# A change to a kernel

A Trainium2 kernel in raw Bass. Each change is traced through the code before it is run; then its result is given, and at the end why.

## The inputs

From the reference program:

~~~python
D_MODEL = 1024
BATCH = 1
SEQ = 128
DEPTH = 2
DEC_BATCH = 1
DEC_SEQ = 512
PAST_LEN = 128
GRID_W = 64
N_MIXERS = 2
N_MLA = (DEPTH + 1) // 2
N_CONV = DEPTH // 2
N_HEADS = 8
Q_LORA = 512
KV_LORA = 256
QK_NOPE = 128
QK_ROPE = 64
QK_DIM = QK_NOPE + QK_ROPE
V_DIM = 128
ROPE_THETA = 10000.0
CONV_WIDTH = 31
CONV_PAD = (CONV_WIDTH - 1) // 2
D_FF = ((8 * D_MODEL // 3 + 255) // 256) * 256
Q_BLOCK = 128
EPS = 1e-6
kernel_name = "hybrid_mla_conformer_diffusion_step"
_drawn_inputs = setup_inputs
def setup_inputs(seed: int = 0) -> dict:
    key = jax.random.key(seed)
    ks = iter(jax.random.split(key, 64))
    f32 = jnp.float32
    def w(shape, fan_in, mult=1.0):
        return jax.random.normal(next(ks), shape, f32) * (mult * fan_in ** -0.5)
    def gain(shape):
        return 1.0 + 0.02 * jax.random.normal(next(ks), shape, f32)
    def bias(shape):
        return 0.01 * jax.random.normal(next(ks), shape, f32)
    D = D_MODEL
    return {
        "x_prompt": jax.random.normal(next(ks), (BATCH, SEQ, D), f32),
        "x_sample": jax.random.normal(next(ks), (DEC_BATCH, DEC_SEQ, D), f32),
        "cache_ckv": jax.random.normal(next(ks), (DEC_BATCH, N_MLA, PAST_LEN, KV_LORA), f32),
        "cache_kpe": jax.random.normal(next(ks), (DEC_BATCH, N_MLA, PAST_LEN, QK_ROPE), f32),
        "c": jax.random.normal(next(ks), (DEC_BATCH, D), f32),
        "c_ctx": jax.random.normal(next(ks), (D,), f32),
        "w_mod": w((DEPTH, D, 6 * D), D, 0.5),
        "b_mod": bias((DEPTH, 6 * D)),
        "norm_mix": gain((DEPTH, D)),
        "norm_ffn": gain((DEPTH, D)),
        "mla_w_dq": w((N_MLA, D, Q_LORA), D),
        "mla_q_norm": gain((N_MLA, Q_LORA)),
        "mla_w_uq": w((N_MLA, Q_LORA, N_HEADS * QK_DIM), Q_LORA),
        "mla_w_dkv": w((N_MLA, D, KV_LORA + QK_ROPE), D),
        "mla_kv_norm": gain((N_MLA, KV_LORA)),
        "mla_w_ukv": w((N_MLA, KV_LORA, N_HEADS * (QK_NOPE + V_DIM)), KV_LORA),
        "mla_q_hnorm": gain((N_MLA, QK_DIM)),
        "mla_k_hnorm": gain((N_MLA, QK_DIM)),
        "mla_w_o": w((N_MLA, N_HEADS * V_DIM, D), N_HEADS * V_DIM),
        "conv_w_pw1": w((N_CONV, D, 2 * D), D),
        "conv_b_pw1": bias((N_CONV, 2 * D)),
        "conv_w_dw": w((N_CONV, CONV_WIDTH, D), CONV_WIDTH),
        "conv_b_dw": bias((N_CONV, D)),
        "conv_ln_g": gain((N_CONV, D)),
        "conv_ln_b": bias((N_CONV, D)),
        "conv_w_pw2": w((N_CONV, D, D), D),
        "conv_b_pw2": bias((N_CONV, D)),
        "ffn_w_gate": w((DEPTH, D, D_FF), D),
        "ffn_w_up": w((DEPTH, D, D_FF), D),
        "ffn_w_down": w((DEPTH, D_FF, D), D_FF),
    }
def setup_inputs(seed=0):
    import zlib
    import numpy as np
    out = dict(_drawn_inputs(seed))
    spreads = {}
    factors = {'cache_ckv': 6.065,
     'cache_kpe': 8.0,
     'b_mod': 4.171,
     'norm_mix': 2.968,
     'norm_ffn': 6.611,
     'mla_q_norm': 8.0,
     'mla_kv_norm': 2.949,
     'mla_q_hnorm': 8.0,
     'mla_k_hnorm': 8.0,
     'conv_b_pw1': 64.0,
     'conv_b_dw': 52.423,
     'conv_ln_g': 64.0,
     'conv_ln_b': 64.0,
     'conv_b_pw2': 64.0}
    for name, (base, spread) in spreads.items():
        noise = np.random.default_rng([zlib.crc32(name.encode()), seed]).standard_normal(out[name].shape)
        drawn = base * np.exp(spread * noise) if base else spread * noise
        out[name] = __import__('jax').numpy.asarray(drawn.astype(out[name].dtype))
    for name, factor in factors.items():
        out[name] = (out[name] * factor).astype(out[name].dtype)
    return out
~~~

## The kernel

This version passes the check below. Parts that the changes do not touch are left out, as marked.

~~~python
from contextlib import ExitStack
import numpy as np
import concourse.bass as bass
from concourse import mybir
P = 128
F32 = mybir.dt.float32
F32R = mybir.dt.float32r
I32 = mybir.dt.int32
ALU = mybir.AluOpType
ACT = mybir.ActivationFunctionType
CTX, LAT = 128, 512
TOK = CTX + LAT
# ... lines 13 to 15 left out
KT = D // P
HALF = TOK // 2
# ... lines 18 to 23 left out
TAPS, PAD = 31, 15
# ... lines 25 to 27 left out
RUN = CTX + PAD + LAT
GPW = RUN + 2 * PAD + 3
PE_TAPS = (11, 11, 11, 11, 11, 11, 13, 18)
TAP0 = tuple(sum(PE_TAPS[:i]) for i in range(KT))
CHALF = (RUN + 1) // 2
DIAG_SLOTS = 15
QT = TOK // P
NKT = KEYS // P
DOWN_K = (8, 8, 6)
# ... lines 37 to 42 stand in the diff
PSEGS = ((0, 0, CTX, 0, 0), (0, CTX, HALF, CTX, 1), (1, 0, HALF, HALF, 1))
CSEGS = ((0, 0, CTX, 0), (0, CTX + PAD, CHALF, CTX), (1, 0, RUN - CHALF, CHALF - PAD))
V1 = {"b_mod": 0, "norm_mix": 96, "norm_ffn": 112}
V2, NV2 = {}, 0
for _n, _w in (("q_norm", 4), ("kv_norm", 2), ("b_pw1", 16), ("b_dw", 8), ("ln_g", 8), ("ln_b", 8),
               ("b_pw2", 8), ("c", 8), ("c_ctx", 8), ("gq", 1), ("gk", 1), ("gq_pe", 1), ("gk_pe", 1)):
    V2[_n] = NV2
# ... lines 50 to 63 left out
            rot[b + i, b + q + i] = 1.0
    return (np.concatenate([cos, cos]).astype(np.float32), np.concatenate([sin, sin]).astype(np.float32), rot)
COLG = 32
GROUPS = P // COLG
# ... lines 68 to 75 stand in the diff
HOLD = 12
LAST_DOWN = (1, len(DOWN_K) - 1)
Y_GROUPS = ((0, 4), (4, 7), (7, 8))
def tile_order():
    o = ["vec"] + [("x", k) for k in range(KT)]
    norm = lambda n: [("stat", n), ("rb", n)]
    o += [("stat", "mix0"), ("rb", "mix0"), "late", "mrow", "mods"]
    o += [("dq", m) for m in range(QLT)]
    o += [("dkv", 0), ("stat", "cq"), ("dkv", 1), ("rb", "cq"), ("dkv", 2), ("stat", "ck")]
# ... lines 85 to 99 left out
    def ffn(l):
        r = [("stat", f"ffn{l}"), ("gate", l, 0), ("rb", f"ffn{l}"), ("gate", l, 1), ("up", l, 0), ("up", l, 1)]
        for step, (kind, a, _) in enumerate(ffn_steps()):
            mh = [("mh", step - 1)] if l == 0 and step else []
            if kind == "pair":
                r += [("gate", l, a), ("gate", l, a + 1), *mh, ("up", l, a), ("up", l, a + 1)] if a else []
            else:
                r += [("down", l, a, 0), *mh]
# ... lines 108 to 114 stand in the diff
    o += ["mu"] + norm("ln") + [("pw2", m) for m in range(KT)] + ffn(1)
    o += [("y", KT - 1)]
    return {n: i for i, n in enumerate(o)}
def ffn_steps():
# ... lines 119 to 126 left out
def program(nc, x_prompt, x_sample, cache_ckv, cache_kpe, c, c_ctx, w_mod, b_mod, norm_mix, norm_ffn,
# ... lines 128 to 134 left out
    with ctx:
        base = (nc.sbuf_base + 63) // 64 * 64
# ... lines 137 to 141 left out
        def sb(name, shape, at, dt=F32):
            return nc.alloc_sbuf_tensor_at(name, shape, dt, offset=at)
        R_X, R_HH, R_HL = region(KT * TOK * 4), region(KT * HW * 4), region(KT * HW * 4)
        R_HID = region(2 * HID_SLOTS * TOK * 4)
        R_RAW, R_WH, R_WL = region(2 * UNIT * 4), region(2 * UNIT * 4), region(2 * UNIT * 4)
        R_MOD = region(2 * 1024 * 4)
        R_T = [region(TOK * 4) for _ in range(8)]
# ... lines 149 to 166 left out
        SQ = [sb(f"SQ{i}", [P, TOK], R_T[i]) for i in range(2)]
        TMP = [sb(f"TMP{i}", [P, TOK], R_T[2 + i]) for i in range(2)]
        ACTV = [sb(f"ACTV{i}", [P, TOK], R_T[4 + i]) for i in range(2)]
# ... lines 170 to 172 left out
        RSTD = sb("RSTD", [P, TOK], R_T[7])
# ... lines 174 to 204 left out
        OL = sb("OL", [P, HEADS, TOK], R_HID + 20480, F32R)
# ... lines 206 to 210 left out
        PTCH = sb("PTCH", [P, CTX], R_T[0] + 4096, F32R)
        PTCL = sb("PTCL", [P, CTX], R_T[0] + 4608, F32R)
        DIAGN = sb("DIAGN", [P, QT, P], R_T[4])
        DIAGK = [sb(f"DIAGK{t}", [P, P], R_RAW + 1536 * 4 + (t // 4) * UNIT * 4 + (t % 4) * P * 4) for t in range(NKT)]
# ... lines 215 to 225 stand in the diff
        SH = sb("SH", [P, KT, TOK], R_HID, F32R)
        SL = sb("SL", [P, KT, TOK], R_HID + KT * TOK * 4, F32R)
        YROWS = sb("YROWS", [P, QT, D], R_HH)
        def small(name, shape, dt=F32):
# ... lines 230 to 238 left out
        VT2 = small("VT2", [P, NV2])
        WTAP = small("WTAP", [P, KT, TAPS])
        SC = small("SC", [P, KT, COLG])
        PICK = small("PICK", [P, 2])
        MODV = small("MODV", [P, 2, 2, 48])
# ... lines 244 to 246 left out
        BIAS0 = small("BIAS0", [P, 2, 2])
# ... lines 248 to 260 left out
        def sem(name):
            if name not in sems:
                sems[name] = ctx.enter_context(nc.semaphore(name))
            return sems[name]
        mm_done = sem("mm_done")
# ... lines 266 to 271 left out
        def tile2(name):
            s = T[name] % 4
            return PS[:, 2 * s:2 * s + 2, :]
        def free_of(name):
            return tile_read[T[name] % 4]
        def filled(eng, name):
            eng.wait_ge(mm_done, T[name] + 1)
        def was_read(eng, name):
            eng.wait_ge(free_of(name), T[name] // 4 + 1)
# ... lines 281 to 293 left out
        def row2(ap):
            return ap.rearrange("p (b t) -> p b t", b=2)
        def cols(w, c0, n=256):
# ... lines 297 to 333 left out
        U = {u[0]: i for i, u in enumerate(units)}
# ... lines 335 to 450 left out
        def _(pe):
# ... lines 452 to 475 left out
            def unscaled(name, w, a, wait, between, used=None):
                ps = begin(name)
                o = [ps[:, 0, 0:HALF], ps[:, 1, 0:SHIFTS]]
                for k in range(KT):
                    wait(k)
                    wa = a + k * 256
                    ins = split3(o, w[0][:, wa:wa + P], w[1][:, wa:wa + P],
                                 [(HH[:, k, 0:HALF], HL[:, k, 0:HALF]), (HH[:, k, HALF:HALF + SHIFTS], HL[:, k, HALF:HALF + SHIFTS])],
                                 k == 0, k == KT - 1)
                    if used is not None and k < KT - 1:
                        ins.then_inc(used, 1)
                    between(k)
                ins.then_inc(mm_done, 1)
# ... lines 489 to 523 left out
            def stat(n, before=0, after=0):
                ps = begin(("stat", n))
                hold_clock(ps, before)
                pe.wait_ge(sem("sq_added"), NORMS[n])
                for t in range(QT):
                    ins = mm(ps[:, 0, t:t + 1], SUM[:, t * P:(t + 1) * P], ONES[:, 0:1], start=True, stop=True)
                ins.then_inc(mm_done, 1)
                hold_clock(ps, after)
                return ps
# ... lines 533 to 535 left out
                    pe.wait_ge(sem("diag_ready"), first + t + 1)
# ... lines 537 to 747 left out
            def g_wait(n):
                return lambda k: pe.wait_ge(sem("g_ready"), KT * FIRST[n] + k + 1)
            def ffn(l):
                n = f"ffn{l}"
                w = unit_begin(("gate", l, 0))
                unscaled(("gate", l, 0), w, 0, g_wait(n), lambda k: stat(n) if k == 3 else None)
                unscaled(("gate", l, 1), w, P, g_wait(n), lambda k: spread(("rb", n), diagn, DIAGS[n]) if k == RB_STEP else None,
                         sem("g_used"))
                for step, (kind, a, f0) in enumerate(ffn_steps()):
                    part = None
                    if kind == "pair":
                        for g in ("gate", "up"):
# ... lines 760 to 762 left out
                            if a == 0:
                                pair([(g, l, 0), (g, l, 1)], w, HH, HL, h_wait(APPLY[f"ffn{l}"]))
                                continue
                            for j in range(2):
# ... lines 767 to 769 left out
                                product((g, l, a + j), w, j * P, KT, 256, HH, HL, between=part if g == "up" and j == 0 else None).then_inc(mm_done, 1)
                    else:
                        pe.wait_ge(sem("hid_ready"), FT * l + f0 + DOWN_K[a])
                        for m in range(0, KT, 2):
                            w = unit_begin(("down", l, a, m))
                            for j in range(2):
# ... lines 776 to 779 left out
                                for k in range(DOWN_K[a]):
# ... lines 781 to 785 left out
                                    if summing and k < DOWN_K[a] - 1:
                                        half_sum(pm, step - 1, k)
# ... lines 788 to 790 left out
            def output_rows(k):
                ps = begin(("y", k))
                was_read(pe, ("down", *LAST_DOWN, k))
                for t in range(QT):
# ... lines 795 to 806 stand in the diff
                pe.wait_ge(sem("gp_lo"), i + 1)
                for j in range(PE_TAPS[i]):
                    n = TAP0[i] + j
                    pe.wait_ge(sem("tap_lo"), n + 1)
                    ins = split3(halves(ps, CHALF), TDH[:, n % DIAG_SLOTS, :], TDL[:, n % DIAG_SLOTS, :],
                                 [(GPH[i % 2][:, j + b * CHALF:j + (b + 1) * CHALF], GPL[i % 2][:, j + b * CHALF:j + (b + 1) * CHALF])
                                  for b in range(2)], j == 0, j == PE_TAPS[i] - 1)
                    if j < PE_TAPS[i] - 1:
                        ins.then_inc(sem("tap_used"), 1)
                ins.then_inc(mm_done, 1)
# ... lines 817 to 824 stand in the diff
                    conv(0)
                    continue
                for j, n in enumerate(("a", "b")):
                    product((n, i), w, j * P, KT, 256, HH, HL).then_inc(mm_done, 1)
# ... lines 829 to 859 left out
        def _(act):
# ... lines 861 to 863 left out
            def round_units(upto):
                while n_hi[0] <= min(upto, len(units) - 1):
                    u = n_hi[0]
                    act.wait_ge(raw_landed[u % 2], landed[u])
                    if u >= 2:
                        filled(act, unit_last[u - 2])
                    n = units[u][1]
                    A(WH[:, u % 2, 0:n], RAW[:, u % 2, 0:n], ACT.Copy).then_inc(hi_done, 1)
                    n_hi[0] += 1
            def square(norm, m, src, tiles=KT):
# ... lines 874 to 877 left out
                dst = SQ[m % 2][:] if len(src.shape) == 2 else row2(SQ[m % 2][:])
                A(dst, src, ACT.Square).then_inc(sem("sq_made"), 1)
            def spread_copy(name, dst, n):
                filled(act, name)
# ... lines 882 to 887 stand in the diff
                    if norm in FIRST:
                        if k < KT - 1:
                            act.wait_ge(sem("g_used"), (KT - 1) * FIRST[norm] + k + 1)
                        else:
                            filled(act, ("b", 0) if norm == "mix1" else ("gate", l, 1))
                    for a, b, s in SEGS:
                        ins = A(HH[:, k, a:b], SCALED[k % 3][:, a:b], ACT.Identity,
                                bias=MODV[:, l, s, 24 * half + k:24 * half + k + 1])
                    ins.then_inc(sem("part_hi"), 1)
                    if between is not None:
                        between(k)
            def gained(norm, m, l, half):
                if m == 0:
                    A(HH[:, :, TOK:TOK + 2], MODV[:, l, :, 24 * half:24 * half + KT].rearrange("p s k -> p k s"),
                      ACT.Copy).then_inc(sem("shift_hi"), 1)
# ... lines 903 to 909 left out
            A(SC[:, :, 0], VT2[:, V2["c_ctx"]:V2["c_ctx"] + KT], ACT.Silu).then_inc(sem("sc_ready"), 1)
            A(SC[:, :, 1], VT2[:, V2["c"]:V2["c"] + KT], ACT.Silu).then_inc(sem("sc_ready"), 1)
# ... lines 912 to 917 left out
            A(CKH[:, :, CTX:CTX + PAST], ps[:, 1, 0:KVL].rearrange("p (j t) -> p j t", j=KVT), ACT.Copy).then_inc(sem("cache_hi"), 1)
            round_units(0)
            filled(act, "mrow")
            A(MROW[:], tile2("mrow")[:, 0, :], ACT.Copy).then_inc(free_of("mrow"), 1)
            apply("mix0", 0, 0)
            for m in range(QLT):
# ... lines 924 to 927 left out
                A(row2(CQRAW[:, m, :]), tile2(("dq", m))[:, :, 0:HALF], ACT.Copy).then_inc(free_of(("dq", m)), 1)
            round_units(U[("dkv", 0)] + 1)
            for m in range(KVT):
                filled(act, ("dkv", m))
                square("ck", m, tile2(("dkv", m))[:, :, 0:HALF], KVT)
                A(row2(CKRAW[:, m, :]), tile2(("dkv", m))[:, :, 0:HALF], ACT.Copy).then_inc(free_of(("dkv", m)), 1)
            spread_copy(("rb", "cq"), RSTD, QT)
            round_units(U[("dkv", 2)] + 1)
            for m in range(QLT):
                act.wait_ge(sem("cq_t"), m + 1)
                A(CQH[:, m, :], TMP[m % 2][:], ACT.Copy).then_inc(sem("cq_hi"), 1)
# ... lines 939 to 943 left out
            ins.then_inc(free_of(n), 1)
# ... lines 945 to 947 left out
            def queries(h):
# ... lines 949 to 954 left out
                A(row2(QSQ[:]), tile2(n)[:, :, 0:HALF], ACT.Square).then_inc(sem("qn_hi"), 1)
                if h % 2 == 0:
                    n = ("pe", h)
                    filled(act, n)
                    A(row2(PESQ[:]), tile2(n)[:, :, 0:HALF], ACT.Square).then_inc(sem("pe_sq"), 1)
            def keys(h):
# ... lines 961 to 964 left out
                A(k2(KNH[:]), tile2(n)[:, :, 0:KEYS // 2], ACT.Copy).then_inc(sem("kn_hi"), 1)
                if h % 2 == 0:
                    act.wait_ge(sem("q_rotated"), h // 2 + 1)
                    A(QPH[:], PEG[:], ACT.Copy).then_inc(sem("qp_hi"), 1)
            def values(h):
                n = ("v", h)
                filled(act, n)
                A(VH[:].rearrange("p (b j) v -> p b (j v)", b=2), tile2(n)[:, :, 0:3 * P], ACT.Copy).then_inc(sem("v_hi"), 1)
            def round_output(k):
                was_read(act, ("o", k, 2))
                A(OH[:, k, :], O[:, k, :], ACT.Copy).then_inc(sem("o_hi"), 1)
            queries(0)
            spread_copy(("rb", "ck"), RSTD, QT)
            for m in range(KVT):
                act.wait_ge(sem("ck_t"), m + 1)
                A(CKH[:, m, 0:CTX], CKRAW[:, m, 0:CTX], ACT.Copy)
                A(CKH[:, m, CTX + PAST:KEYS], CKRAW[:, m, CTX:TOK], ACT.Copy).then_inc(sem("ck_hi"), 1)
            act.wait_ge(sem("kp_rotated"), 1)
            A(KPH[:], KPSQ[:], ACT.Copy).then_inc(sem("kp_hi"), 1)
            keys(0)
            filled(act, "ctxout")
            A(CKOUT[:], tile2("ctxout")[:, 0, 0:KVL + ROPE], ACT.Copy).then_inc(free_of("ctxout"), 1)
            values(0)
            spread_copy(("rk", 0), RK, NKT)
            for h in range(HEADS):
# ... lines 990 to 996 left out
                for t in range(QT):
                    n = ("pt", h, t)
                    filled(act, n)
                    if t == 0:
                        A(PTCH[:], tile2(n)[:, 0, 0:P], ACT.Copy).then_inc(sem("pt_hi"), 1)
# ... lines 1002 to 1013 left out
                if h < N_ROWS:
                    filled(act, ("ma", h))
                    A(MROWA[:], tile2(("ma", h))[:, 0, :], ACT.Copy).then_inc(free_of(("ma", h)), 1)
                for g in range(3):
# ... lines 1018 to 1020 left out
                    A(O[:, h, a:b], tile2(n)[:, 0, 0:b - a], ACT.Copy).then_inc(free_of(n), 1)
# ... lines 1022 to 1026 left out
            for m in range(KT):
                if m % 2 == 0:
                    round_units(U[("wo", m)] + 1)
# ... lines 1030 to 1032 left out
            def half_scale(l, steps):
                for i in range(n_bg[0], n_bg[0] + steps * (l == 0)):
                    act.wait_ge(sem("bgw_first"), i + 1)
                    w = BGW[i % BG_SLOTS][:]
                    A(w, w, ACT.Copy, scale=SC[:, i % KT, 1:2]).then_inc(sem("bgw_scaled"), 1)
# ... lines 1038 to 1058 stand in the diff
                            if a >= 2:
                                was_read(act, ("up", l, a + j - 2))
                            A(row2(ACTV[j][:]), tile2(n)[:, :, 0:HALF], ACT.Silu).then_inc(free_of(n), 1)
                        round_units(U[("up", l, a)] + 1)
                        half_scale(l, 2)
                        for j in range(2):
                            was_read(act, ("up", l, a + j))
                            A(HIDH[:, (a + j) % HID_SLOTS, :], TMP[j][:], ACT.Copy).then_inc(sem("hid_hi"), 1)
                            half_scale(l, 2)
                    else:
                        for m in range(KT):
                            if m % 2 == 0:
                                round_units(U[("down", l, a, m)] + 1)
# ... lines 1072 to 1077 stand in the diff
                                output_copy(m - 1)
            def output_copy(k):
                n = ("y", k)
                filled(act, n)
                for bank, t, e in ((0, 0, 3), (1, 3, QT)):
# ... lines 1083 to 1089 stand in the diff
                    n = TAP0[i] + j
                    if n >= DIAG_SLOTS:
                        tap_done(act, n - DIAG_SLOTS)
# ... lines 1093 to 1106 stand in the diff
                    act.wait_ge(sem("gated_first"), 1)
                else:
                    was_read(act, ("a", i))
                A(GPH[i % 2][:], GP[i % 2][:], ACT.Copy).then_inc(sem("gp_hi"), 1)
            for i in range(KT):
                n = ("b", i)
                if i:
# ... lines 1114 to 1117 left out
                    A(row2(ACTV[i % 2][:]), tile2(n)[:, :, 0:HALF], ACT.Sigmoid, bias=VT2[:, c0:c0 + 1]).then_inc(free_of(n), 1)
# ... lines 1119 to 1129 left out
            for k in range(KT):
# ... lines 1131 to 1134 left out
                A(ACTV[k % 2][:], SCALED[k % 3][:], ACT.Silu, bias=VT2[:, c0:c0 + 1]).then_inc(sem("swish"), 1)
                act.wait_ge(sem("swish"), k + 1)
                A(SH[:, k, :], ACTV[k % 2][:], ACT.Copy).then_inc(sem("part_hi"), 1)
# ... lines 1138 to 1146 left out
        def _(dve):
            V = nc.vector
            n_lo, n_add, n_chain, n_t, n_part, n_bg = [0], [0], [0], [0], [0], [0]
            def link(ins):
                n_chain[0] += 1
                ins.then_inc(sem("dve_chain"), 1)
                dve.wait_ge(sem("dve_chain"), n_chain[0])
            def split_units(upto):
                while n_lo[0] <= min(upto, len(units) - 1):
                    u = n_lo[0]
                    dve.wait_ge(hi_done, u + 1)
                    n = units[u][1]
                    V.tensor_tensor(WL[:, u % 2, 0:n], RAW[:, u % 2, 0:n], WH[:, u % 2, 0:n].bitcast(F32),
                                    ALU.subtract).then_inc(lo_done, 1)
                    n_lo[0] += 1
            def add_sum(m, a, b):
                if n_add[0] and m > 1:
                    dve.wait_ge(sem("sq_added"), n_add[0])
                V.tensor_tensor(SUM[:], a if m == 1 else SUM[:], b, ALU.add).then_inc(sem("sq_added"), 1)
                n_add[0] += 1
            def add_square(norm, m, tiles=KT):
                base = SQ_BASE[norm]
                dve.wait_ge(sem("sq_made"), base + m + 1)
# ... lines 1170 to 1180 left out
            def norm(n, dim):
                filled(dve, ("stat", n))
                s = ("stat", n)
                V.tensor_scalar(RS[:, 0, 0:QT], tile2(s)[:, 0, 0:QT], 1.0 / dim, EPS, ALU.mult, ALU.add).then_inc(free_of(s), 1)
                was_read(dve, s)
                inverse_root()
            def inverse_root():
                rsqrt(QT)
                for t in range(QT):
                    V.tensor_scalar(DIAGN[:, t, :], EYE[:], RS[:, 1, t:t + 1], None, ALU.mult).then_inc(sem("diag_ready"), 1)
            def first_chunk(ch):
                src = tile2("mods")[:, 0, :].rearrange("p (i g c) -> p g i c", i=4, g=GROUPS)[:, 2 * ch:2 * ch + 2]
# ... lines 1193 to 1196 left out
            def mod_read_chunk(n, ch, t0, tiles):
                l, j = divmod(ch, 6)
                filled(dve, n)
                src = tile2(n)[:, 0, 0:2 * tiles].rearrange("p (k s) -> p k s", s=2)
# ... lines 1201 to 1204 left out
                ins.then_inc(free_of(n), 1)
# ... lines 1206 to 1215 left out
            def half_steps(l, steps):
                for i in range(n_bg[0], n_bg[0] + steps * (l == 0)):
                    j, k = divmod(i, KT)
                    if k == 0 and j >= 2:
                        filled(dve, ("mh", j - 2))
                    dve.wait_ge(bgw_landed[i % BG_SLOTS], 16 * (i // BG_SLOTS + 1))
                    if k:
                        dve.wait_ge(sem("bgw_first"), i)
                    acc, w, c = BGACC[j % 2][:, 0, :], BGW[i % BG_SLOTS][:], SC[:, k, 0:1]
                    if k == 0:
                        ins = V.tensor_scalar(acc, w, c, None, ALU.mult)
                    else:
                        ins = V.scalar_tensor_tensor(out=acc, in0=w, scalar=c, in1=acc, op0=ALU.mult, op1=ALU.add)
                    ins.then_inc(sem("bgw_first"), 1)
                n_bg[0] += steps * (l == 0)
            def mod_half(j):
                mod_read_chunk(("mh", j), FIRST_BG + j // 2, 4 * (j % 2), 4)
            def gain_low(norm, m, l, half):
                if m == 0:
                    dve.wait_ge(sem("shift_hi"), FIRST[norm] + 1)
                    V.tensor_tensor(HL[:, :, TOK:TOK + 2], MODV[:, l, :, 24 * half:24 * half + KT].rearrange("p s k -> p k s"),
                                    HH[:, :, TOK:TOK + 2].bitcast(F32), ALU.subtract)
                dve.wait_ge(sem("g_hi"), KT * FIRST[norm] + m + 1)
                for a, b, s in SEGS:
# ... lines 1240 to 1254 stand in the diff
                    if k >= 3:
                        dve.wait_ge(sem("h_ready"), KT * APPLY[norm_name] + k - 2)
                    for a, b, s in SEGS:
                        ins = V.scalar_tensor_tensor(out=SCALED[k % 3][:, a:b], in0=X[:, k, a:b], scalar=GAIN[:, l, half, s, k:k + 1],
                                                     in1=RSTD[:, a:b], op0=ALU.mult, op1=ALU.mult)
                    ins.then_inc(sem("t_ready"), 1)
                    n_t[0] += 1
                scale(0)
                for k in range(KT):
                    if k + 1 < KT:
                        scale(k + 1)
                    n_part[0] += 1
                    dve.wait_ge(sem("t_ready"), n_t[0] - (k + 1 < KT))
                    dve.wait_ge(sem("part_hi"), n_part[0])
                    for a, b, s in SEGS:
                        ins = V.scalar_tensor_tensor(out=HL[:, k, a:b], in0=SCALED[k % 3][:, a:b],
                                                     scalar=MODV[:, l, s, 24 * half + k:24 * half + k + 1],
                                                     in1=HH[:, k, a:b].bitcast(F32), op0=ALU.add, op1=ALU.subtract)
                    ins.then_inc(sem("h_ready"), 1)
                    if midway is not None and k == MIDWAY:
                        midway()
            def residual(n, m, l, which):
# ... lines 1277 to 1281 left out
                ins.then_inc(free_of(n), 1)
# ... lines 1283 to 1285 left out
            V.tensor_reduce(out=PICK[:], in_=EYE[:].rearrange("p (g c) -> p c g", g=GROUPS)[:, 0:2, :],
                            op=ALU.add, axis=mybir.AxisListType.X).then_inc(sem("pick_made"), 1)
# ... lines 1288 to 1290 left out
            V.tensor_copy(VT2[:], ps[:, 0, P:P + NV2]).then_inc(free_of("vec"), 1)
            for k in range(KT):
# ... lines 1293 to 1295 left out
                V.tensor_copy(X[:, k, 3 * P:TOK], tile2(n)[:, 1, 0:2 * P]).then_inc(free_of(n), 1)
# ... lines 1297 to 1308 left out
            V.tensor_copy(KPRAW[:, CTX:CTX + PAST], ps[:, 1, KVL:KVL + P]).then_inc(free_of("late"), 1)
# ... lines 1310 to 1312 left out
            first_chunk(1).then_inc(free_of("mods"), 1)
# ... lines 1314 to 1329 left out
            def query_scale(m):
# ... lines 1331 to 1333 left out
                V.scalar_tensor_tensor(out=TMP[m % 2][:], in0=CQRAW[:, m, :], scalar=g, in1=RSTD[:],
                                       op0=ALU.mult, op1=ALU.mult).then_inc(sem("cq_t"), 1)
            query_scale(0)
            for m in range(QLT):
# ... lines 1338 to 1341 left out
                V.tensor_tensor(CQL[:, m, :], TMP[m % 2][:], CQH[:, m, :].bitcast(F32), ALU.subtract).then_inc(sem("cq_ready"), 1)
            dve.wait_ge(sem("cq_ready"), QLT)
            norm("ck", KVL)
            def queries(h):
# ... lines 1346 to 1348 left out
                V.scalar_tensor_tensor(out=row2(QNL[:]), in0=tile2(n)[:, :, 0:HALF], scalar=GQK[:, 0:1],
                                       in1=row2(QNH[:]).bitcast(F32), op0=ALU.mult, op1=ALU.subtract).then_inc(free_of(n), 1)
                if h % 2 == 0:
                    n = ("pe", h)
                    dve.wait_ge(sem("pe_sq"), h // 2 + 1)
                    V.tensor_scalar(row2(PEG[:]), tile2(n)[:, :, 0:HALF], VT2[:, V2["gq_pe"]:V2["gq_pe"] + 1], None,
                                    ALU.mult).then_inc(free_of(n), 1)
# ... lines 1356 to 1374 left out
            def head_norm(h):
# ... lines 1376 to 1378 left out
                V.tensor_tensor(HST[:, QT:QT + NKT], tile2(n)[:, 0, QT:QT + NKT], KPSS[:], ALU.add).then_inc(free_of(n), 1)
# ... lines 1380 to 1383 left out
                for t in range(NKT):
                    V.tensor_scalar(DIAGK[t][:], EYE[:], RS[:, 1, QT + t:QT + t + 1], None, ALU.mult).then_inc(sem("diag_ready"), 1)
            def values(h):
# ... lines 1387 to 1389 left out
                V.tensor_tensor(v2(VL[:]), tile2(n)[:, :, 0:3 * P], v2(VH[:]).bitcast(F32), ALU.subtract).then_inc(free_of(n), 1)
            def split_output(k):
                dve.wait_ge(sem("o_hi"), k + 1)
                V.tensor_tensor(OL[:, k, :], O[:, k, :], OH[:, k, :].bitcast(F32), ALU.subtract).then_inc(sem("o_split"), 1)
            queries(0)
            was_read(dve, ("rb", "ck"))
            for m in range(KVT):
                g = VT2[:, V2["kv_norm"] + m:V2["kv_norm"] + m + 1]
                V.scalar_tensor_tensor(out=CKRAW[:, m, :], in0=CKRAW[:, m, :], scalar=g, in1=RSTD[:],
                                       op0=ALU.mult, op1=ALU.mult).then_inc(sem("ck_t"), 1)
            for m in range(KVT):
# ... lines 1401 to 1403 left out
                V.tensor_tensor(CKL[:, m, CTX + PAST:KEYS], CKRAW[:, m, CTX:TOK], CKH[:, m, CTX + PAST:KEYS].bitcast(F32),
                                ALU.subtract).then_inc(sem("ck_ready"), 1)
            filled(dve, "kpstat")
            V.tensor_copy(KPSS[:], tile2("kpstat")[:, 0, 0:NKT]).then_inc(free_of("kpstat"), 1)
            was_read(dve, "kpstat")
            V.tensor_scalar(KPSQ[:], KPRAW[:], VT2[:, V2["gk_pe"]:V2["gk_pe"] + 1], None, ALU.mult).then_inc(sem("kpg_ready"), 1)
# ... lines 1410 to 1412 left out
            V.tensor_tensor(ROPET[:], tile2("kprot")[:, 0, :], SIN[:], ALU.mult).then_inc(free_of("kprot"), 1)
# ... lines 1414 to 1416 left out
            V.tensor_tensor(late, late, ROPET[:], ALU.add).then_inc(sem("kp_rotated"), 1)
            dve.wait_ge(sem("kp_rotated"), 1)
            dve.wait_ge(sem("kp_hi"), 1)
            V.tensor_tensor(KPL[:], KPSQ[:], KPH[:].bitcast(F32), ALU.subtract).then_inc(sem("kp_ready"), 1)
# ... lines 1421 to 1424 left out
            for h in range(HEADS):
                was_read(dve, ("rk", h))
                def peak(t):
# ... lines 1428 to 1433 left out
                    V.tensor_tensor_reduce(out=o, in0=i0, in1=i1, scale=1.0, scalar=-3.0e38, op0=ALU.mult, op1=ALU.max,
                                           accum_out=MAX8[:, t:t + 1]).then_inc(free_of(n), 1)
                    was_read(dve, n)
                    V.scalar_tensor_tensor(out=NB8[:, t:t + 1], in0=MAX8[:, t:t + 1], scalar=-1.0, in1=RQ[h % 2][:, t:t + 1],
                                           op0=ALU.mult, op1=ALU.mult).then_inc(sem("nb_ready"), 1)
                def normalise(t):
# ... lines 1440 to 1442 left out
                    V.tensor_scalar(p, p, REC8[:, t:t + 1], None, ALU.mult).then_inc(sem("prob_ready"), 1)
# ... lines 1444 to 1450 left out
                for t in range(QT):
                    n = ("pt", h, t)
                    dve.wait_ge(sem("pt_hi"), QT * h + t + 1)
                    if t == 0:
                        V.tensor_tensor(PTCL[:], tile2(n)[:, 0, 0:P], PTCH[:].bitcast(F32), ALU.subtract).then_inc(free_of(n), 1)
                    else:
# ... lines 1457 to 1461 left out
                        ins.then_inc(free_of(n), 1)
# ... lines 1463 to 1466 left out
                else:
                    split_units(U[("wo", 0)])
# ... lines 1469 to 1472 left out
                if h + 1 < HEADS:
                    values(h + 1)
            filled(dve, ("o", HEADS - 1, 2))
            split_output(HEADS - 1)
# ... lines 1477 to 1504 stand in the diff
                        half_steps(l, 2)
                        split_units(U[("up", l, a)] + 1)
                        half_steps(l, 2)
                        if l == 0 and step:
                            mod_half(step - 1)
                        for j in range(2):
                            n = ("up", l, a + j)
                            if a == 0:
                                dve.wait_ge(sem("first_act"), FIRST_ACTS[l] + j + 1)
                            else:
                                was_read(dve, ("gate", l, a + j))
                            filled(dve, n)
                            V.tensor_tensor(row2(TMP[j][:]), tile2(n)[:, :, 0:HALF], row2(ACTV[j][:]), ALU.mult).then_inc(free_of(n), 1)
                            half_steps(l, 2)
                        for j in range(2):
                            was_read(dve, ("up", l, a + j))
                            dve.wait_ge(sem("hid_hi"), FT * l + a + j + 1)
                            V.tensor_tensor(HIDL[:, (a + j) % HID_SLOTS, :], TMP[j][:], HIDH[:, (a + j) % HID_SLOTS, :].bitcast(F32),
                                            ALU.subtract).then_inc(sem("hid_ready"), 1)
# ... lines 1524 to 1547 stand in the diff
                else:
                    was_read(dve, ("b", i))
                    n = ("a", i)
                    filled(dve, n)
                    if i >= 2:
                        filled(dve, ("cv", i - 2))
                    for bank, a, b, t, s in PSEGS:
                        to = t + PAD if s == 0 else t + 2 * PAD
                        ins = V.scalar_tensor_tensor(out=GP[i % 2][:, to:to + b - a], in0=tile2(n)[:, bank, a:b],
                                                     scalar=VT2[:, V2["b_pw1"] + i:V2["b_pw1"] + i + 1],
                                                     in1=ACTV[i % 2][:, t:t + b - a], op0=ALU.add, op1=ALU.mult)
                    ins.then_inc(free_of(n), 1)
# ... lines 1560 to 1563 left out
                V.tensor_tensor(GPL[i % 2][:], GP[i % 2][:], GPH[i % 2][:].bitcast(F32), ALU.subtract).then_inc(sem("gp_lo"), 1)
# ... lines 1565 to 1574 left out
            def joined(i):
# ... lines 1576 to 1580 left out
                ins.then_inc(free_of(n), 1)
# ... lines 1582 to 1598 left out
            for i in range(KT):
                V.scalar_tensor_tensor(out=row2(Y[:, i, :]), in0=tile2("mu")[:, :, 0:HALF], scalar=-1.0 / D,
                                       in1=row2(Y[:, i, :]), op0=ALU.mult, op1=ALU.add).then_inc(sem("y_centred"), 1)
            V.tensor_copy(MAX8[:, 0:1], tile2("mu")[:, 0, 0:1]).then_inc(free_of("mu"), 1)
            filled(dve, ("stat", "ln"))
            V.tensor_reduce(out=LNSS[:], in_=tile2(("stat", "ln"))[:, 0, 0:QT * KT // 2].rearrange("p (t k) -> p t k", k=KT // 2),
                            op=ALU.add, axis=mybir.AxisListType.X).then_inc(free_of(("stat", "ln")), 1)
# ... lines 1606 to 1609 left out
            def ln_scale(k):
                V.scalar_tensor_tensor(out=SCALED[k % 3][:], in0=Y[:, k, :], scalar=VT2[:, V2["ln_g"] + k:V2["ln_g"] + k + 1],
                                       in1=RSTD[:], op0=ALU.mult, op1=ALU.mult).then_inc(sem("t_ready"), 1)
            ln_scale(0)
            for k in range(KT):
# ... lines 1615 to 1620 left out
                V.tensor_tensor(SL[:, k, :], ACTV[k % 2][:], SH[:, k, :].bitcast(F32), ALU.subtract).then_inc(sem("h_ready"), 1)
# ... lines 1622 to 1647 left out
~~~

## The check

Each version is built for the chip and then run in the instruction-level simulator with its race detector on. The run must end, and the outputs must be finite and agree with the reference within bounds. A version can fail by a data race, a semaphore race, a deadlock, NaN or inf, wrong values, a read of memory that it has not written, or a refusal by the build. The simulator fills memory that was never written with NaN and refuses most reads of bytes that still belong to an earlier tile.

## Change 1, to the kernel above

~~~diff
--- before.py
+++ after.py
@@ -37,6 +37,7 @@
 HW = TOK + 4
 SHIFTS = HALF + 2
 FIRST_ACTS = (0, 3)
+FIRST_SCALED = (0, 4)
 HID_SLOTS = 10
 UNIT = 2048
 SEGS = ((0, CTX, 0), (CTX, TOK, 1))
@@ -68,8 +69,9 @@
 N_ROWS = 6
 ROW_SLOTS = 4
 MOD_SLOTS = KT
-RB_STEP = 1
-MIDWAY = 5
+RB_STEP = 0
+GLU_RB_STEP = 2
+MIDWAY = 4
 FIRST_BG = 5
 N_HALF = 2 * (12 - FIRST_BG)
 BG_SLOTS = 6
@@ -108,7 +110,7 @@
                 for m in range(1, KT):
                     r += [("down", l, a, m)] + ([("y", m - 1)] if (l, a) == LAST_DOWN else [])
         return r
-    o += ffn(0) + [("stat", "mix1"), ("a", 0), ("mh", N_HALF - 1), ("rb", "mix1"), ("b", 0)]
+    o += ffn(0) + [("stat", "mix1"), ("mh", N_HALF - 1), ("a", 0), ("rb", "mix1"), ("b", 0)]
     for i in range(1, KT):
         o += [("a", i), ("b", i), ("cv", i - 1)]
     o += [("cv", KT - 1)]
@@ -215,11 +217,11 @@
         ROWS = sb("ROWS", [P, P], R_PE + 3072)
         ROWS2 = sb("ROWS2", [NV2, P], R_PE + 3584)
         GP = [sb(f"GP{i}", [P, GPW], R_HID + 20480 + 2752 * i) for i in range(2)]
-        GPH = [sb(f"GPH{i}", [P, GPW], R_HID + 25984 + 2752 * i, F32R) for i in range(2)]
-        GPL = [sb(f"GPL{i}", [P, GPW], R_HID + 31488 + 2752 * i, F32R) for i in range(2)]
-        YACC = [sb(f"YACC{i}", [P, RUN], R_HID + 36992 + 2688 * i) for i in range(2)]
-        WTH = sb("WTH", [P, KT, TAPS], R_HID + 42368, F32R)
-        WTL = sb("WTL", [P, KT, TAPS], R_HID + 43392)
+        WTH = sb("WTH", [P, KT, TAPS], R_HID + 30720, F32R)
+        WTL = sb("WTL", [P, KT, TAPS], R_HID + 31744)
+        GPH = [sb(f"GPH{i}", [P, GPW], R_HID + 32768 + 2752 * i, F32R) for i in range(2)]
+        GPL = [sb(f"GPL{i}", [P, GPW], R_HID + 38272 + 2752 * i, F32R) for i in range(2)]
+        YACC = [sb(f"YACC{i}", [P, RUN], R_HID + 43776 + 2688 * i) for i in range(2)]
         TDH = sb("TDH", [P, DIAG_SLOTS, P], R_P, F32R)
         TDL = sb("TDL", [P, DIAG_SLOTS, P], R_P + DIAG_SLOTS * P * 4, F32R)
         Y = sb("Y", [P, KT, TOK], R_HID)
@@ -795,12 +797,15 @@
                     ins = tr(ps[:, t // 3, (t % 3) * P:(t % 3 + 1) * P], X[:, k, t * P:(t + 1) * P], EYE[:])
                 ins.then_inc(mm_done, 1)
             ffn(0)
-            def last_rows(k):
-                if k == 0:
+            def glu_sums(k):
+                if k == 3:
+                    stat("mix1")
+                if k == 5:
                     ps = half_begin(N_HALF - 1)
                     for c in range(4):
                         half_sum(ps, N_HALF - 1, c)
-                if k == RB_STEP:
+            def glu_root(k):
+                if k == GLU_RB_STEP:
                     spread(("rb", "mix1"), diagn, DIAGS["mix1"])
             def conv(i):
                 ps = begin(("cv", i))
@@ -817,8 +822,8 @@
             for i in range(KT):
                 w = unit_begin(("glu", i))
                 if i == 0:
-                    unscaled(("a", 0), w, 0, g_wait("mix1"), lambda k: stat("mix1") if k == 3 else None)
-                    unscaled(("b", 0), w, P, g_wait("mix1"), last_rows, sem("g_used"))
+                    unscaled(("a", 0), w, 0, g_wait("mix1"), glu_sums)
+                    unscaled(("b", 0), w, P, g_wait("mix1"), glu_root, sem("g_used"))
                     continue
                 if i == 1:
                     pair([("a", 1), ("b", 1)], w, HH, HL, h_wait(APPLY["mix1"]))
@@ -882,6 +887,15 @@
                 ps = tile2(name)
                 A(dst[:, 0:3 * P], ps[:, 0, 0:3 * P], ACT.Copy)
                 A(dst[:, 3 * P:n * P], ps[:, 1, 0:(n - 3) * P], ACT.Copy).then_inc(free_of(name), 1)
+            def first_copy(n, dst, j, base=None):
+                filled(act, n)
+                A(row2(dst[:]), tile2(n)[:, :, 0:HALF], ACT.Copy)
+                cols = tile2(n)[:, 1, HALF:SHIFTS]
+                if base is None:
+                    ins = A(BIAS0[:, j, :], cols, ACT.Copy)
+                else:
+                    ins = A(BIAS0[:, j, :], cols, ACT.Identity, bias=VT2[:, base:base + 1])
+                ins.then_inc(free_of(n), 1)
             def apply(norm, l, half, between=None):
                 for k in range(KT):
                     act.wait_ge(sem("t_ready"), KT * APPLY[norm] + k + 1)
@@ -1038,21 +1052,23 @@
                 n_bg[0] += steps * (l == 0)
             def first_gates(l):
                 for j in range(2):
-                    was_read(act, ("gate", l, j))
+                    act.wait_ge(sem("first_scaled"), FIRST_SCALED[l] + j + 1)
                     for a, b, s in SEGS:
                         ins = A(ACTV[j][:, a:b], ACTV[j][:, a:b], ACT.Silu, bias=BIAS0[:, j, s:s + 1])
                     ins.then_inc(sem("first_act"), 1)
             def ffn(l):
                 n = f"ffn{l}"
                 round_units(U[("up", l, 0)])
+                first_copy(("gate", l, 0), ACTV[0], 0)
                 spread_copy(("rb", n), RSTD, QT)
-                apply(n, l, 1)
+                apply(n, l, 1, lambda k: first_copy(("gate", l, 1), ACTV[1], 1) if k == 2 else None)
+                round_units(U[("up", l, 0)] + 1)
                 for kind, a, f0 in ffn_steps():
                     if kind == "pair":
                         round_units(U[("gate", l, a)] + 1)
-                        half_scale(l, 2)
                         if a == 0:
                             first_gates(l)
+                        half_scale(l, 2)
                         for j in range(2 if a else 0):
                             n = ("gate", l, a + j)
                             filled(act, n)
@@ -1072,6 +1088,8 @@
                             if l == 0 and a == len(DOWN_K) - 1:
                                 was_read(act, ("down", l, a, m))
                                 square("mix1", m, X[:, m, :])
+                                if m == KT - 2:
+                                    A(WTH[:], WTAP[:], ACT.Copy).then_inc(sem("wth_ready"), 1)
                                 gained("mix1", m, 1, 0)
                             half_scale(l, 1)
                             if (l, a) == LAST_DOWN and m:
@@ -1083,7 +1101,6 @@
                     ins = A(YROWS[:, t:e, k * P:(k + 1) * P], tile2(n)[:, bank, 0:(e - t) * P].rearrange("p (t c) -> p t c", c=P), ACT.Copy)
                 ins.then_inc(free_of(n), 1)
             ffn(0)
-            A(WTH[:], WTAP[:], ACT.Copy).then_inc(sem("wth_ready"), 1)
             round_units(U[("glu", 1)])
             def tap_diagonals(i, first=0, end=TAPS):
                 for j in range(first, min(end, PE_TAPS[i])):
@@ -1093,14 +1110,19 @@
                     A(TDH[:, n % DIAG_SLOTS, :], EYE[:], ACT.Copy, scale=WTH[:, i, j:j + 1].bitcast(F32))
                     A(TDL[:, n % DIAG_SLOTS, :], EYE[:], ACT.Copy, scale=WTL[:, i, j:j + 1]).then_inc(sem("tap_lo"), 1)
             def first_gate(k):
-                tap_diagonals(0, 2 * k, 2 * k + 2)
-                if k == MIDWAY:
-                    was_read(act, ("b", 0))
+                tap_diagonals(0, k + 4, k + 5)
+                if k == 1:
+                    first_copy(("b", 0), ACTV[0], 1, V2["b_pw1"] + KT)
+                if k == MIDWAY + 1:
+                    act.wait_ge(sem("first_scaled"), FIRST_SCALED[0] + 3)
                     for a, b, s in SEGS:
                         ins = A(ACTV[0][:, a:b], ACTV[0][:, a:b], ACT.Sigmoid, bias=BIAS0[:, 1, s:s + 1])
                     ins.then_inc(sem("first_act"), 1)
+            act.wait_ge(sem("taps_split"), 1)
+            filled(act, ("mh", N_HALF - 1))
+            tap_diagonals(0, 0, 4)
+            first_copy(("a", 0), SQ[1], 0, V2["b_pw1"])
             spread_copy(("rb", "mix1"), RSTD, QT)
-            act.wait_ge(sem("taps_split"), 1)
             apply("mix1", 1, 0, first_gate)
             def gated(i):
                 if i == 0:
@@ -1240,15 +1262,9 @@
                     ins = V.scalar_tensor_tensor(out=HL[:, m, a:b], in0=X[:, m, a:b], scalar=GAIN[:, l, half, s, m:m + 1],
                                                  in1=HH[:, m, a:b].bitcast(F32), op0=ALU.mult, op1=ALU.subtract)
                 ins.then_inc(sem("g_ready"), 1)
-            def scaled_first(n, dst, j, base):
-                filled(dve, n)
-                V.tensor_tensor(row2(dst[:]), tile2(n)[:, :, 0:HALF], row2(RSTD[:]), ALU.mult)
-                src = tile2(n)[:, 1, HALF:SHIFTS]
-                if base is None:
-                    ins = V.tensor_copy(BIAS0[:, j, :], src)
-                else:
-                    ins = V.tensor_scalar(BIAS0[:, j, :], src, VT2[:, base:base + 1], None, ALU.add)
-                ins.then_inc(free_of(n), 1)
+            def scaled_first(n, dst):
+                was_read(dve, n)
+                V.tensor_tensor(dst[:], dst[:], RSTD[:], ALU.mult).then_inc(sem("first_scaled"), 1)
             def apply(norm_name, l, half, midway=None):
                 was_read(dve, ("rb", norm_name))
                 def scale(k):
@@ -1477,28 +1493,35 @@
             def residuals(name, l, which, norm_name, step=None):
                 nl, half = {"ffn0": (0, 1), "mix1": (1, 0), "ffn1": (1, 1), None: (0, 0)}[norm_name]
                 for m in range(KT):
-                    if m % 2 == 0:
+                    if m == 0:
                         split_units(U[name(m)] + 1)
+                    if step is not None and m:
+                        half_steps(l, 1)
                     residual(name(m), m, l, which)
-                    if step is not None:
+                    if step is not None and m == 0:
                         half_steps(l, 1)
-                        if l == 0 and m == 0:
+                        if l == 0:
                             mod_half(step - 1)
                     if norm_name and m:
                         add_square(norm_name, m - 1)
                         gain_low(norm_name, m - 1, nl, half)
+                    if m % 2 == 0:
+                        split_units(U[name(m)] + 1)
+                    if norm_name == "mix1" and m == KT - 2:
+                        dve.wait_ge(sem("wth_ready"), 1)
+                        V.tensor_tensor(WTL[:], WTAP[:], WTH[:].bitcast(F32), ALU.subtract).then_inc(sem("taps_split"), 1)
                 if norm_name:
                     add_square(norm_name, KT - 1)
                     gain_low(norm_name, KT - 1, nl, half)
             residuals(lambda m: ("wo", m), 0, 2, "ffn0")
             def ffn(l):
                 n = f"ffn{l}"
-                def first_gates():
-                    for j in range(2):
-                        scaled_first(("gate", l, j), ACTV[j], j, None)
                 norm(n, D)
                 split_units(U[("up", l, 0)])
-                apply(n, l, 1, first_gates)
+                apply(n, l, 1)
+                split_units(U[("up", l, 0)] + 1)
+                for j in range(2):
+                    scaled_first(("gate", l, j), ACTV[j])
                 for step, (kind, a, f0) in enumerate(ffn_steps()):
                     if kind == "pair":
                         split_units(U[("gate", l, a)] + 1)
@@ -1524,24 +1547,25 @@
                     else:
                         residuals(lambda m: ("down", l, a, m), l, 5, "mix1" if l == 0 and a == len(DOWN_K) - 1 else None, step)
             ffn(0)
+            for i in range(2):
+                V.memset(GP[i][:], 0.0).then_inc(sem("gp_zero"), 1)
             norm("mix1", D)
             mod_half(N_HALF - 1)
-            dve.wait_ge(sem("wth_ready"), 1)
-            V.tensor_tensor(WTL[:], WTAP[:], WTH[:].bitcast(F32), ALU.subtract).then_inc(sem("taps_split"), 1)
-            for i in range(2):
-                link(V.memset(GP[i][:], 0.0))
             split_units(U[("glu", 1)])
             def first_glu():
-                scaled_first(("b", 0), ACTV[0], 1, V2["b_pw1"] + KT)
-                scaled_first(("a", 0), SQ[1], 0, V2["b_pw1"])
-                was_read(dve, ("a", 0))
+                scaled_first(("b", 0), ACTV[0])
+                scaled_first(("a", 0), SQ[1])
+            def first_gated():
+                dve.wait_ge(sem("gp_zero"), 2)
                 dve.wait_ge(sem("first_act"), FIRST_ACTS[0] + 3)
+                dve.wait_ge(sem("first_scaled"), FIRST_SCALED[0] + 4)
                 for a, b, s in SEGS:
                     to = a + PAD if s == 0 else a + 2 * PAD
                     ins = V.scalar_tensor_tensor(out=GP[0][:, to:to + b - a], in0=SQ[1][:, a:b], scalar=BIAS0[:, 0, s:s + 1],
                                                  in1=ACTV[0][:, a:b], op0=ALU.add, op1=ALU.mult)
                 ins.then_inc(sem("gated_first"), 1)
             apply("mix1", 1, 0, first_glu)
+            first_gated()
             def gated(i):
                 if i == 0:
                     dve.wait_ge(sem("gated_first"), 1)
~~~

### Trace

1. The diff in order.
 - Constants: FIRST_SCALED (0, 4), RB_STEP 1 to 0, GLU_RB_STEP 2, MIDWAY 5 to 4.
 - Tile order: ("mh", 13) moves before ("a", 0).
 - SBUF: WTH, WTL, GPH, GPL and YACC move inside R_HID.
 - PE: glu_sums holds stat and the last half sum inside ("a", 0); glu_root spreads at k = 2 of ("b", 0).
 - ACT: new first_copy evacuates the first PSUM tiles to ACTV[0], ACTV[1], SQ[1] and BIAS0. first_gates waits on first_scaled. half_scale follows first_gates. The WTH copy moves into the last down pass at m = 6. Tap diagonals start earlier.
 - DVE: scaled_first becomes an in-place SBUF multiply with first_scaled. residuals is reordered. WTL is made at m = 6. The GP memsets signal gp_zero. first_gated is separate.

2. Counts of first_scaled. ffn(0) increments twice (1, 2), the glu part twice (3, 4), ffn(1) twice (5, 6). ACT waits for 1 and 2, then `FIRST_SCALED[0] + 3` = 3, then 5 and 6. DVE waits for 4. first_glu scales ("b", 0) first, so value 3 means ACTV[0] is scaled. first_act stays at 2, 3, 5. The counts agree.

3. Tile order against PE order. Let stat be tile s. Then mh = s+1, a = s+2, rb = s+3, b = s+4. PE completes stat at k = 3 of a, mh at k = 5, a at k = 7, rb at k = 2 of b, then b. The mm_done order matches T. In ffn, stat at k = 3 of gate 0, gate 0, rb at k = 0 of gate 1, gate 1 also matches. Each tile gets one free_of increment: first_copy replaces the one scaled_first gave.

4. Space in R_HID, 2·10·640·4 = 51200 bytes. GP ends at 20480 + 5504 = 25984. WTH is 30720 to 31712 and WTL 31744 to 32736. GPH is 32768 to 38272, GPL to 43776, YACC to 49152. It fits with no overlap among these. Is WTH live over a hidden tile? HIDL starts at 25600, so slot 2 is 30720 to 33280. The last down pass uses tiles 16 to 21, which are slots 6, 7, 8, 9, 0, 1. Slot 2 last held tile 12, read in the middle pass. `was_read(act, ("down", l, a, m))` precedes the WTH copy, so that space is free.

5. GP covers HIDH slots 8 and 9 and part of HIDL slot 0, all live in the last pass. The memsets follow ffn(0) on DVE, whose last residual needs down tile 7. PE matmuls complete in program order by the Trainium skill's TensorE page, so those reads are over. SL later covers WTH and WTL; the tap diagonals are ordered ahead through tap_lo and mm_done.

6. wth_ready: can DVE at m = 6 wait for ever? ACT at m = 6 needs residual(6), already issued ahead on DVE, and square 6, whose SQ[0] was released by add_square(4) at m = 5. It then copies WTH before gained(6). DVE asks for gain_low(6) only at m = 7. No cycle.

7. split_units in residuals. At m = 0 it splits through the unit for m = 2. After residual(2) it splits the unit for m = 4, needed first by tile 4. After residual(4) it splits the unit for m = 6. Each comes before the residual that depends on it. half_steps is still 8 per down pass, and a pair gives 8, so 14·8 = 112 steps are met on both engines.

8. ffn on ACT, new order:
 `first_copy(("gate", l, 0), ACTV[0], 0)`
 `spread_copy(("rb", n), RSTD, QT)`
 The copy waits only for `filled(act, n)`, mm_done at gate 0, and writes ACTV[0] through row2, all 640 columns. Who else holds those bytes at that time? `ACTV = [sb(f"ACTV{i}", [P, TOK], R_T[4 + i]) ...]` and `DIAGN = sb("DIAGN", [P, QT, P], R_T[4])`. QT = 5, so DIAGN is 5·128·4 = 2560 bytes, and ACTV[0] is 640·4 = 2560 bytes at the same offset. They are the same bytes.

9. DIAGN's life in ffn(0). DVE norm waits for stat, then `V.tensor_scalar(DIAGN[:, t, :], EYE[:], RS[:, 1, t:t + 1], ...)` writes it and increments diag_ready. PE uses the diagonals in `spread(("rb", n), diagn, DIAGS[n])`, which runs at k = 0 of gate 1, after gate 0's increment. The body of diagn is left out, but the wait on diag_ready and its name tie it to this buffer; the DVE write alone is fully printed.

10. Is there an order between the ACT write and those accesses? Gate 0 finishes after k = 7. stat sits at k = 3, and nothing in gate 0 waits on diag_ready. DVE meanwhile runs norm: one RS op, rsqrt, five diagonals. ACT's round_units before the copy waits on raw landings and older tiles, not on diag_ready. DVE's norm likewise waits for stat, not for ACT's copy. So the DVE writes of DIAGN and the ACT write of ACTV[0] have no order either way. The PE spread follows gate 0's increment, and ACT's write follows the same increment, so these are unordered too.

11. Was it safe before? scaled_first ran inside apply, after `was_read(dve, ("rb", norm_name))`, when the spread had finished reading DIAGN. The new order moves the write of ACTV[0] ahead of that wait. It repeats in ffn(1).

12. The glu part. ("a", 0) goes to SQ[1] before the spread, and ACTV[0] is filled only at k = 1 of apply, after spread_copy of rb. SQ[1]'s last reader, add_square(7), is ordered by sq_added through stat and mh. The early taps wait for mh, which covers R_P if BGACC lies there (its placement is left out). That site avoids DIAGN, unlike step 8.

13. gate 1's copy into ACTV[1] lies in R_T[5], beyond DIAGN's 2560 bytes, and comes after rb. BIAS0 column j is written by ACT and read after a wait on first_scaled. Nothing further there.

14. Weighing. No hang or space fault appears. The one fault is the write of ACTV[0] over DIAGN in ffn(0), unordered with the DVE diagonals and the PE reads on every schedule. Wrong RSTD values could follow, but the race detector should meet the overlap first. The forecast is a data race.

Verdict before the run: it fails with a data race (chance of passing: 4 in 100).

### Result

The version failed with a data race.

~~~text
RaceCondition: Single-core race (core 0)
WRITE(ACTV0_78) without proper synchronization with prior op READ(DIAGN_120) which is PE instruction #2697, but this WRITE is only synchronized with PE instructions through #2690.
Prior Instruction I-4231 :  PE Matmult wait:S[diag_ready]>=64 out=[dt.float32@PS_set+2048:[[4096, 128], [1, 128]]] in=[dt.float32@DIAGN_120_set:[[640, 128], [1, 128]], dt.float32@ONES_147_set:[[128, 128], [1, 128]]] start_tensor_calc=True stop_tensor_calc=True tile_size=(128, 128) tile_position=(0, 0) 
Current Instruction I-13599 : ACT Activation wait:S[mm_done]>=202 out=[dt.float32@ACTV0_78_set:[[640, 128], [1, 640]]] in=[dt.float32@PS_set+1024:[[4096, 128], [512, 2], [1, 320]], 0, 1, 0] func=ActivationFunctionType.Copy 
~~~

## Trying a fix

Steps 8 to 10 found it. ACT's I-13599 writes ACTV0_78 after mm_done 202, covering PE only through #2690; matmul #2697, waiting for diag_ready 64, reads DIAGN_120 in those bytes. The copy must also follow the whole spread, which `spread_copy` already awaits.

~~~diff
--- before.py
+++ after.py
@@ -1060,6 +1060,6 @@
                 n = f"ffn{l}"
                 round_units(U[("up", l, 0)])
+                spread_copy(("rb", n), RSTD, QT)
                 first_copy(("gate", l, 0), ACTV[0], 0)
-                spread_copy(("rb", n), RSTD, QT)
                 apply(n, l, 1, lambda k: first_copy(("gate", l, 1), ACTV[1], 1) if k == 2 else None)
                 round_units(U[("up", l, 0)] + 1)
~~~

The wait for `rb` orders the copy after all five diagonal reads and, through diag_ready, after DVE's writes, in both ffn calls. Gate 0's PSUM slot is needed again only by the second up tile, four tiles later, so holding it longer closes no cycle. No count or address changes. The glu copy into ACTV[0] already follows its spread. The remaining risk is a second race in the moved taps or the reordered last down pass, whose left-out lines cannot be checked. Chance of passing: 84 in 100.

The patched version passed the check.

The run confirms that copying gate 0 after `spread_copy` removes the reported race in both `ffn` calls, and that nothing else in the change fails the check; the patched version was not run on a chip. The patch cures the fault. It gives up the copy of gate 0 into `ACTV[0]` before the spread has finished, but keeps the evacuation on ACT. The printed glu copy into `ACTV[0]` needs no mending.

## Why change 1 failed

Before the change, DVE wrote `ACTV[0]` inside `apply`, after `was_read(dve, ("rb", norm_name))`, so the spread was over.

The rule is the code's aliasing and waits. The Trainium skill's architecture page says engines run in parallel, ordered only by semaphores, and calls unsynced access to the same memory a real hazard. A chip could therefore get wrong `RSTD` values (not run).

The trace in hindsight. Steps 8 to 10 decided it. Step 10's other pair, DVE's diagonal writes against the same ACT write, is equally unordered in the failing code but not reported; the patched version's wait on `rb` orders both. Step 9 rested partly on `diagn`, whose body is left out; the message's `DIAGN` operand settles it. Step 12 rested on BGACC's left-out placement; only the simulator pass of the patched version speaks to that, and says nothing of a chip.

To carry over. When the evacuation of a PSUM tile moves to another engine and ahead of a wait, compare the destination's byte range with every buffer that shares any of those bytes, and check that the remaining waits order the copy after their last reads and writes.
